# A change to a kernel

A Trainium2 kernel in raw Bass. Each change is traced through the code before it is run; then its result is given, and at the end why.

## The inputs

From the reference program:

~~~python
D_MODEL = 1024
BATCH = 1
SEQ = 512
DEPTH = 1
SSM_WIDTH = 512
SSM_GROUP = 16
SSM_GROUPS = SSM_WIDTH // SSM_GROUP
SSM_STATE = 64
DT_MIN = 0.001
DT_MAX = 0.1
N_HEADS = 8
N_KV_HEADS = 2
HEAD_DIM = 64
Q_PER_KV = N_HEADS // N_KV_HEADS
ATTN_WIDTH = N_HEADS * HEAD_DIM
KV_WIDTH = N_KV_HEADS * HEAD_DIM
WINDOW = 128
BLOCK = 128
SPLITS = (SSM_WIDTH,
          SSM_WIDTH + ATTN_WIDTH,
          SSM_WIDTH + ATTN_WIDTH + KV_WIDTH,
          SSM_WIDTH + ATTN_WIDTH + 2 * KV_WIDTH,
          SSM_WIDTH + ATTN_WIDTH + 2 * KV_WIDTH + D_MODEL)
IN_COLS = SSM_WIDTH + ATTN_WIDTH + 2 * KV_WIDTH + 2 * D_MODEL
N_GROUPS = 4
EXPERTS_PER_GROUP = 4
N_EXPERTS = N_GROUPS * EXPERTS_PER_GROUP
TOP_K = 2
D_EXPERT = 256
EPS = 1e-6
NEG = -1e30
kernel_name = "hybrid_s5_swa_sink_hmoe"
~~~

The reference program's inputs, by name, type and shape:

~~~text
x: float32 [1, 512, 1024]
norm_mix: float32 [1, 1024]
w_in: float32 [1, 1024, 3328]
ssm_lam_re: float32 [1, 32, 64]
ssm_lam_im: float32 [1, 32, 64]
ssm_log_dt: float32 [1, 32]
ssm_b_re: float32 [1, 32, 64, 16]
ssm_b_im: float32 [1, 32, 64, 16]
ssm_c_re: float32 [1, 32, 16, 64]
ssm_c_im: float32 [1, 32, 16, 64]
ssm_d: float32 [1, 512]
w_ssm_glu_val: float32 [1, 512, 1024]
w_ssm_glu_gate: float32 [1, 512, 1024]
q_norm: float32 [1, 64]
k_norm: float32 [1, 64]
attn_sinks: float32 [1, 8]
w_attn_up: float32 [1, 512, 1024]
w_out: float32 [1, 1024, 1024]
norm_ffn: float32 [1, 1024]
w_coarse: float32 [1, 1024, 4]
w_fine: float32 [1, 1024, 16]
w_expert_up: float32 [1, 16, 1024, 512]
w_expert_down: float32 [1, 16, 256, 1024]
~~~

## The kernel

This version passes the check below. Parts that the changes do not touch are left out, as marked.

~~~python
import math
from contextlib import ExitStack
import concourse.bass as bass
from concourse import mybir
F32 = mybir.dt.float32
F32R = mybir.dt.float32r
I32 = mybir.dt.int32
U32 = mybir.dt.uint32
ALU = mybir.AluOpType
ACT = mybir.ActivationFunctionType
AX_X = mybir.AxisListType.X
P = 128
# ... lines 13 to 19 left out
def hybrid_layer(nc, x, norm_mix, w_in, lam_re, lam_im, log_dt, b_re, b_im, c_re, c_im, d_skip,
# ... lines 21 to 24 left out
    TT = SEQ // P
# ... lines 26 to 39 left out
    NG = w_coarse.shape[2]
    NE = w_fine.shape[2]
    EPG = NE // NG
# ... lines 43 to 51 left out
    h2_rows = nc.dram_tensor("h2_rows", [SEQ, D], F32, kind="Internal").ap()
    out_rows = out[0]
    with ExitStack() as ctx:
        def sb(name, shape, dt=F32):
            return ctx.enter_context(nc.sbuf_tensor(name, shape, dt))
        def sem(name):
            return ctx.enter_context(nc.semaphore(name))
# ... lines 59 to 66 left out
        n_front = sum(sizes[name] for name in front)
        arenas = [sb("arena_front", [P, n_front]), sb("arena_back", [P, sum(sizes.values()) - n_front])]
# ... lines 69 to 72 left out
        def part(name, start, size, /, **dims):
            o = at[name] + start
            v = arenas[0][:, o:o + size] if name in front else arenas[1][:, o - n_front:o - n_front + size]
            if dims:
                v = v.rearrange("row (%s) -> row %s" % (" ".join(dims), " ".join(dims)),
                                **{k: d for k, d in list(dims.items())[1:]})
            return v
# ... lines 80 to 136 left out
        x2T = [part("rot", 512 * i, 512, k=4, n=P) for i in range(2)]
# ... lines 138 to 150 left out
        ident = sb("ident", [P, P])
        before = sb("before", [P, P], F32R)
        ones = sb("ones", [P, P], F32R)
        slot_no = sb("slot_no", [P, CAP])
        neg_dist = sb("neg_dist", [P, 2, 2 * P], F32R)
        dist_raw = part("rot", 0, 2 * P)
        slope_eye = rounded("slope_eye", "ga", SLOT - 4 * P, [P, 4, P])
        tok_id = sb("tok_id", [P, TT])
        par_i = sb("par_i", [P, 1], I32)
        par = sb("par", [P, 3])
        half_col = sb("half_col", [P, 16])
        halfpi = sb("halfpi", [P, 1])
        d_col = sb("d_col", [P, CT_])
        qg = sb("qg", [P, 3])
        sink = sb("sink", [P, HEADS])
        ssq = sb("ssq", [P, 3 * TT])
        gain_col = sb("gain_col", [P, DC])
        rstd = sb("rstd", [P, 2 * TT])
        qss = sb("qss", [P, 2 * TT, HEADS])
        qrs = sb("qrs", [P, 2 * TT, HEADS])
        ldt = sb("ldt", [ST, 2, 2])
        prm = sb("prm", [P, 7, ST])
        b_raw = spart("Sre", 0, 512, f=2, s=ST, h=GCH)
        c_raw = spart("Sim", 0, 512, f=2, c=CT_, p=STATE)
        c_exp = part("ga", 0, 1024, f=2, c=CT_, g=2, p=STATE)
        pw = sb("pw", [P, 2, SUB + 1, ST])
        pw_down = sb("pw_down", [P, 2, SUB - 1, ST])
        e1 = sb("e1", [P, 2, 3, ST])
        sc_t = sb("sc_t", [P, 6, ST])
        et = part("rot", 0, 4 * SPC * CH // 2, f=4, s=SPC, n=CH // 2)
# ... lines 181 to 186 stand in the diff
        lg = part("att", 400, GT * EPG, g=GT, e=EPG)
        below = part("att", 480, GT * EPG, g=GT, e=EPG)
        kept = part("att", 560, TT * NE, t=TT, e=NE)
        top = part("att", 624, GT)
        best_group = part("att", 644, TT * NG, t=TT, g=NG)
        both_sums = part("att", 660, 4 * TT, f=4, t=TT)
        chosen = rounded("chosen", "att", 704, [P, TT, NE])
        tg = rounded("tg", "att", 1024, [P, NE, TT, 4])
        pos = sb("pos", [P, NE, TT])
        flag_f = sb("flag_f", [P, 1])
        flag = sb("flag", [1, 1], I32)
        idx_all = sb("idx_all", [P, NE], U32)
        idx_half = sb("idx_half", [P, 2, NE - HALVED], U32)
        gate_all = sb("gate_all", [P, NE])
        idx = sb("idx", [P, 2], U32)
        gate = sb("gate", [P, 1])
# ... lines 203 to 206 left out
        sc = [bank("sc0"), bank("sc1")]
# ... lines 208 to 225 left out
        pj_free = [sem("pj_free0"), sem("pj_free1")]
        tp_free = [sem("tp_free0"), sem("tp_free1")]
        uT_done, u4_loaded = sem("uT_done"), sem("u4_loaded")
        qk_evac, qk_var, qk_rstd, qk_norm = sem("qk_evac"), sem("qk_var"), sem("qk_rstd"), sem("qk_norm")
        v_done, qT_done = sem("v_done"), sem("qT_done")
        gates_done = sem("gates_done")
        sc_full, m_ready, exp_done, p_done = (sem(n) for n in ("sc_full", "m_ready", "exp_done", "p_done"))
        slopes_done = sem("slopes_done")
        sum_ready = sem("sum_ready")
        pT_done, av_done = sem("pT_done"), sem("av_done")
        prm_act, prm_dve = sem("prm_act"), sem("prm_dve")
        rows_done, cexp_done, bbd_done = (sem(n) for n in ("rows_done", "cexp_done", "bbd_done"))
# ... lines 238 to 244 stand in the diff
        x2_done = sem("x2_done")
        n2_done, h2_scaled, h2T_done, lg_full = (sem(n) for n in ("n2_done", "h2_scaled", "h2T_done", "lg_full"))
        h2_stored = [sem(f"h2_stored{t}") for t in range(TT)]
        r_dve, r_act, r_pe = sem("r_dve"), sem("r_act"), sem("r_pe")
        route_done, flag_done = sem("route_done"), sem("flag_done")
        dve_chain, pool_chain = sem("dve_chain"), sem("pool_chain")
        pick_done, idx_full, idx_done = (sem(n) for n in ("pick_done", "idx_full", "idx_done"))
        gathered = [sem("gathered0"), sem("gathered1")]
        x2_stored, y_added = sem("x2_stored"), sem("y_added")
        half_added = [sem("half_added0"), sem("half_added1")]
        xt_full, xt_done, th_done, act_done = (sem(n) for n in ("xt_full", "xt_done", "th_done", "act_done"))
        up_high_done, up_low_done = sem("up_high_done"), sem("up_low_done")
# ... lines 257 to 282 left out
        def uses(order, key):
            n = order.index(key)
# ... lines 285 to 306 left out
        def piece_used(eng, n):
            if n == P_KV:
                eng.wait_ge(pj_full, pj_order.index(("qkv", TT - 1)) + 1)
            elif n < P_Q:
                eng.wait_ge(pj_full, pj_order.index(("u", 2 * (n - P_U) + 1)) + 1)
            elif n < P_G:
                eng.wait_ge(pj_full, pj_order.index(("qkv", 2 * TT - 1)) + 1)
            elif n < P_M:
                eng.wait_ge(pj_full, pj_order.index(("gate", 2 * (n - P_G) + 1)) + 1)
# ... lines 316 to 319 left out
        UNITS = [(hf, t) for hf in range(2) for t in range(TT)]
# ... lines 321 to 331 left out
        def piece_loads(n):
            return sum(16 * (3 if pieces[j][0] == "merge" else 1) for j in range(n % 2, n + 1, 2))
        def split_high(n):
# ... lines 335 to 337 left out
            elif P_Q <= n < P_G:
                nc.scalar.wait_ge(tp_full, tp_order.index(("ct", 1)) + 1)
            elif 2 <= n < P_OUT:
                piece_used(nc.scalar, n - 4 if P_G <= n < P_G + 2 else n - 2)
            z = piece_size(n)
            nc.scalar.activation(w_high[split_place(n)][:, 0:z], raw[n % 2][:, 0:z], ACT.Copy).then_inc(high_done, 1)
        def split_low(eng, n):
            eng.wait_ge(high_done, n + 1)
            z = piece_size(n)
            s = split_place(n)
            eng.tensor_tensor(w_low[s][:, 0:z], raw[n % 2][:, 0:z], w_high[s][:, 0:z].bitcast(F32), ALU.subtract
                              ).then_inc(low_done, 1)
        def all_added(eng):
            eng.wait_ge(y_added, 16 * HALVED)
            for h in range(2):
                eng.wait_ge(half_added[h], 16 * (NE - HALVED))
# ... lines 354 to 359 stand in the diff
            z = piece_size(n)
            pat = "p (%s) -> p %s" % (" ".join(dims), " ".join(dims))
            return [w[split_place(n)][:, 0:z].rearrange(pat, **dims) for w in (w_high, w_low)]
        def zy_parts(dst):
# ... lines 364 to 369 stand in the diff
            return part("att", (m % 2) * 1536, 1536, f=3, t=SEQ)
        def bc(v, shape):
            return v.broadcast_to(shape)
        def h_bank(t, f):
            return (tp, sc)[t % 2][f]
        def qk_part(buf, j, n):
            return buf[j % 2][:, n * (j // 2):n * (j // 2 + 1), :] if j < TT else buf[j % 2][:, 0:HEADS, :]
        block = ctx.enter_context(nc.Block())
        ctx.enter_context(nc.allow_non_contiguous_dma(reason="small parameters"))
        @block.sync
        def _(sp):
            def load_rows(t):
                sp.dma_start(x_in[:, t, :], x[0, t * P:(t + 1) * P, :]).then_inc(x_loaded[t], 16)
            def load_piece(n):
                kind, c0 = pieces[n]
# ... lines 385 to 387 left out
                if kind == "merge":
# ... lines 389 to 391 left out
                else:
                    w = w_in if kind == "in" else w_out
# ... lines 394 to 412 left out
            sp.dma_start(rw[:, :, 0:NG], w_coarse[0].rearrange("(k p) n -> p k n", p=P)).then_inc(small_loaded, 16)
            sp.dma_start(rw[:, :, NG:NG + NE], w_fine[0].rearrange("(k p) n -> p k n", p=P)).then_inc(small_loaded, 16)
# ... lines 415 to 476 left out
        def _(g):
            n_pool = [0]
            def link(ins):
                n_pool[0] += 1
                ins.then_inc(pool_chain, 1)
                g.wait_ge(pool_chain, n_pool[0])
# ... lines 483 to 485 left out
            link(g.memset(ident[:], 0.0))
            g.affine_select(out=ident[:], in_=ident[:], compare_op=ALU.not_equal, fill=1.0, base=0,
# ... lines 488 to 509 left out
            def rotations(c):
                first_rotations(c)
                double_rotations(1, CH // 2)
                g.sem_inc(e_done, 1)
            def first_rotations(c):
                s0 = slice(c * SPC, (c + 1) * SPC)
                if c:
                    g.wait_ge(S_done, c)
# ... lines 518 to 577 left out
            for e in range(NE):
# ... lines 579 to 584 left out
                elif e in LISTS:
                    g.wait_ge(idx_done, LISTS.index(e) + 1)
# ... lines 587 to 591 left out
            with g.If(over > 0):
                all_added(g)
                with g.Fori(0, MORE * NE) as b:
                    g.wait_ge(o_idx, b + 1)
                    g.sem_inc(gather_turn, 1)
# ... lines 597 to 599 left out
                    g.sem_inc(gather_turn, 1)
# ... lines 601 to 603 left out
        def _(act):
# ... lines 605 to 611 left out
            def turned_high(t):
                for f in range(2):
                    act.wait_ge(h_full, 2 * t + f + 1)
                    act.activation(h_high[:, 4 * f:4 * f + 4, t * P:(t + 1) * P], h_bank(t, f)[:].rearrange("p (k n) -> p k n", k=4),
                                   ACT.Copy).then_inc(h_high_done, 1)
            def qk_out(j):
# ... lines 618 to 623 left out
                if j < TT:
                    act.activation(v_tok[:, j, :], pj[b][:, KW:2 * KW], ACT.Copy).then_inc(v_done, 1)
                act.activation(qk_part(qk_raw, j, KVH), pj[b][:, 0:W], ACT.Copy).then_inc(pj_free[b], 1)
# ... lines 627 to 649 left out
            for c in range(CT_):
                n, b, _ = uses(pj_order, ("u", c))
                act.wait_ge(pj_full, n + 1)
                act.activation(uT[:, c].rearrange("p j n -> p n j"), pj[b][:].rearrange("p (n j) -> p n j", j=SUB),
                               ACT.Copy).then_inc(pj_free[b], 1)
                act.wait_ge(pj_free[b], uses(pj_order, ("u", c))[2] + 1)
                act.sem_inc(uT_done, 1)
# ... lines 657 to 664 left out
            act.activation(neg_dist[:, 1, :], neg_dist[:, 0, :].bitcast(F32), ACT.Copy, scale=2.0 ** (-8.0 * 2 / HEADS)
                           ).then_inc(slopes_done, 1)
            for kv in range(KVH):
                for b in range(2):
                    act.activation(slope_eye[:, 2 * kv + b, :], ident[:], ACT.Copy, scale=2.0 ** (-8.0 * (kv * QPK + b + 1) / HEADS)
                                   ).then_inc(slopes_done, 1)
            def high_zy(n, ready, count):
                act.wait_ge(ready, count)
                dst, src = zy_parts(h_high)[n]
                act.activation(dst, src, ACT.Copy).then_inc(zy_high, 1)
# ... lines 675 to 679 left out
            for i in range(2 * DC + 1):
                if i < 2 * DC:
# ... lines 682 to 688 left out
                    act.sem_inc(gates_done, 1)
                    if i == 2 * DC - 1:
                        high_zy(0, z_done, CT_ - 1)
                if i % 4 == 0 and i < 2 * DC:
                    c = i // 4
                    if c:
                        act.wait_ge(bu_full, c)
                    for f in range(2):
                        n, b, _ = uses(tp_order, ("w", c, f))
                        act.wait_ge(tp_full, n + 1)
                        act.activation(w1T[:, f], tp[b][:], ACT.Copy).then_inc(tp_free[b], 1)
                        act.wait_ge(tp_free[b], uses(tp_order, ("w", c, f))[2] + 1)
                        act.sem_inc(w1T_done, 1)
                if i % 4 == 2:
# ... lines 703 to 709 left out
                    for j in range(SUB):
                        ins = act.activation(toep[j * TCH:(j + 1) * TCH, :, j * TCH:], kps[:, :, 0:(SUB - j) * TCH], ACT.Copy)
                        ins.then_inc(toep_done if j < SUB - 1 else tp_free[b], 1)
                    act.wait_ge(tp_free[b], uses(tp_order, ("k", c))[2] + 1)
                    act.sem_inc(toep_done, 1)
                if i == 2 * DC:
                    gelu_parts(CT_ - 1)
                if i % 2 == 0 and i >= 2:
# ... lines 718 to 721 left out
                    act.activation(qT[:, 2 * kv:2 * kv + 2, blk * P:(blk + 1) * P],
                                   pj[b][:, 0:2 * P].rearrange("p (h q) -> p h q", h=2), ACT.Copy).then_inc(pj_free[b], 1)
                    act.wait_ge(pj_free[b], uses(pj_order, ("av", a))[2] + 1)
                    act.sem_inc(av_done, 1)
                    if a == NQ - 1:
                        high_zy(2, av_done, NQ)
                if i % 2 == 0 and i < 2 * DC:
# ... lines 729 to 733 left out
                    for h in range(QPK):
                        act.activation(probs[a % 2][:, h, 0:W], sc[h % 2][:, (h // 2) * 2 * P:(h // 2) * 2 * P + W], ACT.Exp,
# ... lines 736 to 738 left out
                if i % 2 == 0 and i < 2 * DC:
# ... lines 740 to 742 left out
                    for h in range(QPK):
                        act.activation(probs[a % 2][:, h, 0:W], probs[a % 2][:, h, 0:W], ACT.Copy,
# ... lines 745 to 747 left out
                if i % 4 == 3:
                    c = i // 4
                    act.wait_ge(y_full, c + 1)
                    act.activation(tb[0], mb[0][:], ACT.Copy).then_inc(y_evac, 1)
                if i % 2 == 1:
# ... lines 753 to 755 left out
                    for f in range(2 if a >= KVH else 1):
                        n, b, _ = uses(tp_order, ("pt", a, f))
                        act.wait_ge(tp_full, n + 1)
                        act.activation(pT[:, f], tp[b][:], ACT.Copy).then_inc(tp_free[b], 1)
                        act.wait_ge(tp_free[b], uses(tp_order, ("pt", a, f))[2] + 1)
                        act.sem_inc(pT_done, 1)
            high_zy(3, z_done, CT_)
            def merged_high(m):
                act.wait_ge(merged_done, m + 1)
                act.activation(m_high[:, m, :], merge_tmp(m)[:, 1, :], ACT.Copy).then_inc(m_high_done, 1)
            for m in range(DC):
                split_high(P_M + m + 1)
                if m:
                    merged_high(m - 1)
                if m == DC - 1:
                    split_high(P_OUT + 1)
                act.wait_ge(mg_full, 3 * m + 2)
                if m >= 2:
                    act.wait_ge(mg_free, m - 1)
                act.activation(merge_tmp(m)[:, 0, :], merge_banks(m)[0][:], ACT.Tanh, scale=0.25).then_inc(mg_act, 1)
# ... lines 776 to 782 stand in the diff
                act.activation(part("att", u % 2 * 512, 512), x2[:, t, hf * 512:(hf + 1) * 512], ACT.Square, scale=D ** -0.5,
                               accum_out=ssq[:, TT * (1 + hf) + t:TT * (1 + hf) + t + 1]).then_inc(sq_done, 1)
                if hf == 0:
                    continue
                if t >= 2:
                    act.wait_ge(h2_stored[t - 2], 16)
                act.wait_ge(n2_done, 2 * (t + 1))
                act.wait_ge(rstd_done, TT + t + 1)
                act.activation(h2[t % 2], xg[t % 2], ACT.Copy, scale=rstd[:, TT + t:TT + t + 1]).then_inc(h2_scaled, 1)
# ... lines 792 to 797 stand in the diff
                if i >= 3:
                    act.wait_ge(half_used, i - 2)
                act.activation(up_high[i % 3][:], ring[i % NH], ACT.Copy).then_inc(up_high_done, 1)
            def high_rows(e):
                for f in range(2):
                    act.wait_ge(xt_full, e * 2 + (f + 1))
                    act.activation(xt_high[:, 4 * f:4 * f + 4, :], tp[f][:].rearrange("p (k n) -> p k n", k=4),
                                   ACT.Copy).then_inc(xt_high_done, 1)
            def turned_act(e):
                act.wait_ge(at_full, e + 1)
                act.activation(actT[e % 2][:, 1, :], sc[1][:, P:2 * P], ACT.Copy).then_inc(at_done, 1)
                act.activation(at_high[e % 2][:], sc[1][:, 0:P], ACT.Copy).then_inc(at_done, 1)
            def high_down(e):
# ... lines 811 to 813 left out
                act.activation(dn_high[e][:], down[e % 4][:, 0, :], ACT.Copy).then_inc(dn_high_done, 1)
            def rows_out(e):
# ... lines 816 to 821 left out
                for h in range(2):
# ... lines 823 to 825 left out
                    act.activation(y_out[b][:, h * 512:(h + 1) * 512], y_bank(e, h), ACT.Copy,
# ... lines 827 to 856 left out
            with act.If(over > 0):
                all_added(act)
                with act.Fori(0, MORE) as j:
                    with act.Fori(0, NE) as e:
# ... lines 861 to 863 left out
                        act.activation(actT[0], sc[1][:, 0:2 * P].rearrange("p (k n) -> p k n", k=2), ACT.Copy).then_inc(o_atd, 1)
                        act.wait_ge(o_dn, j * NE + e + 2)
                        for h in range(2):
                            act.activation(y_out[0][:, h * 512:(h + 1) * 512], mb[h][:], ACT.Copy,
# ... lines 868 to 870 left out
        def _(v):
# ... lines 872 to 877 left out
            def link(ins):
                mark(ins)
                settle()
# ... lines 881 to 887 left out
            def gained(hf, t):
                if hf == 0 and t == 0:
                    v.wait_ge(ffn_gain_loaded, 16)
                    for n in range(NP - 2, NP):
                        low_ready(v, n)
                if hf == 0 and t >= 2:
                    v.wait_ge(h2_scaled, t - 1)
                cols = slice(hf * 512, (hf + 1) * 512)
                v.wait_ge(x2_done, 2 * (TT * hf + t + 1))
                tt(xg[t % 2][:, cols], x2[:, t, cols], ffn_gain[:, cols], ALU.mult).then_inc(n2_done, 1)
            def variance2(t):
                v.wait_ge(sq_done, TT + TT + t + 1)
                stt(ssq[:, TT + t:TT + t + 1], ssq[:, TT + t:TT + t + 1], EPS, ssq[:, 2 * TT + t:2 * TT + t + 1], ALU.add, ALU.add
# ... lines 901 to 911 stand in the diff
            def row_piece(u, i):
                hf, t = UNITS[u]
                p_ = 2 * hf + i
                xs = x2[:, t, p_ * 256:(p_ + 1) * 256]
                v.wait_ge(pj_full, n_pj + 2 * u + (i + 1 if u in BY_PIECE else 2))
                stt(xs, out_bank(u, i), 0.5, xs, ALU.mult, ALU.add).then_inc(x2_done, 1)
            def mean_var(dst, n):
                ts(dst, dst, 1.0 / n, EPS, ALU.mult, ALU.add).then_inc(var_done, 1)
            def row_variance(t):
                v.wait_ge(sq_done, t + 1)
                mean_var(ssq[:, t:t + 1], D)
            def turned_low(t):
# ... lines 924 to 975 left out
            v.sem_inc(rows_done, 1)
# ... lines 977 to 986 left out
            v.sem_inc(cexp_done, 1)
            def qk_variance(j):
                H = KVH if j < TT else HEADS
                v.wait_ge(qk_evac, j + 1)
                link(v.tensor_reduce(qss[:, j, 0:H], qk_part(qk_sq, j, KVH), AX_X, ALU.add))
# ... lines 992 to 1018 left out
            v.sem_inc(rot_done, 1)
# ... lines 1020 to 1038 left out
            v.sem_inc(bbd_done, 1)
# ... lines 1040 to 1052 left out
            def qk_normalise(j):
# ... lines 1054 to 1064 left out
                v.sem_inc(qk_norm, 1)
            def qk_turned(j):
# ... lines 1067 to 1076 left out
                v.sem_inc(qT_done, 1)
            def input_weights(c):
# ... lines 1079 to 1087 left out
                v.sem_inc(w1_done, 1)
# ... lines 1089 to 1093 left out
            def output_weights(c):
# ... lines 1095 to 1111 left out
                v.sem_inc(cl_done, 1)
            def score_max(a):
# ... lines 1114 to 1117 left out
                for b in range(2):
                    mark(v.tensor_reduce(smx[:, a % 2, 0, b::2], sc[b][:].rearrange("p (h k) -> p h k", h=2)[:, :, 0:W],
                                         AX_X, ALU.max))
# ... lines 1121 to 1126 left out
                st = lambda i: smx[:, a % 2, i, :]
                v.wait_ge(exp_done, (QPK + 1) * (a + 1))
                link(tt(st(4), st(4), st(3), ALU.add))
                v.reciprocal(st(5), st(4)).then_inc(sum_ready, 1)
            def scan_tile(c):
                v.wait_ge(bu_full, c + 1)
                v.wait_ge(e_done, c + 1)
                if c:
                    v.wait_ge(z_done, c)
                X, Y = (mb[i][:].rearrange("p (q n) -> p q n", q=SPC) for i in range(2))
                mark(tt(tb[0], X, Ec, ALU.mult))
                mark(tt(tb[1], Y, Es, ALU.mult))
# ... lines 1139 to 1145 stand in the diff
                for q in range(SPC):
                    dec = bc(prm[:, 4, c * SPC + q:c * SPC + q + 1], [P, CH])
                    mark(v.tensor_tensor_scan(tb[1][:, q, :], dec, tb[0][:, q, :], 0.0, ALU.mult, ALU.add))
                    mark(v.tensor_tensor_scan(tb[3][:, q, :], dec, tb[2][:, q, :], 0.0, ALU.mult, ALU.add))
                settle()
                L = slice(0, CH - 1)
                wr, wi = tb[1][:, :, L], tb[3][:, :, L]
                if c:
                    v.wait_ge(y_full, c)
                mark(tt(tb[0][:, :, L], wr, Ec[:, :, L], ALU.mult))
                mark(tt(tb[2][:, :, L], wi, Es[:, :, L], ALU.mult))
                settle()
# ... lines 1158 to 1164 left out
                v.sem_inc(S_done, 1)
# ... lines 1166 to 1207 left out
            for i in range(2 * DC + 1):
# ... lines 1209 to 1222 left out
                    output_weights(i // 4 + 1)
                if i == 2 * DC - 1:
                    split_low(v, P_M)
                    v.wait_ge(pj_full, pj_order.index(("gate", i)) + 1)
                    v.wait_ge(av_done, NQ - KVH)
                    dst, src = zy_parts(h_high)[1]
                    mark(v.tensor_copy(dst, src))
                    low_zy(0)
            low_zy(3)
            def merged_low(m):
                v.wait_ge(m_high_done, m + 1)
                mark(tt(m_low[:, m, :], merge_tmp(m)[:, 1, :], m_high[:, m, :].bitcast(F32), ALU.subtract))
# ... lines 1235 to 1240 stand in the diff
                t3 = merge_tmp(m)
                split_low(v, P_M + m + 1)
                if m:
                    merged_low(m - 1)
                if m == DC - 1:
                    split_low(v, P_OUT + 1)
                v.wait_ge(mg_act, m + 1)
                v.wait_ge(mg_full, 3 * (m + 1))
                mark(stt(t3[:, 1, :], t3[:, 0, :], 1.0, V[:], ALU.add, ALU.mult))
                mark(stt(t3[:, 2, :], ta_gate[:, m, :], 1.0, A[:], ALU.add, ALU.mult))
                settle()
                v.sem_inc(mg_free, 1)
# ... lines 1253 to 1264 left out
            for u in range(2, 2 * TT - 1):
                hf, t = UNITS[u]
                if hf:
# ... lines 1268 to 1270 left out
                if hf:
                    gained(1, t)
                    variance2(t)
                turned2(u)
            gained(0, TT - 1)
            last = 2 * TT - 1
            row_piece(last, 0)
            turned2_piece(last, 0)
            row_piece(last, 1)
            gained(1, TT - 1)
            turned2_piece(last, 1)
            variance2(TT - 1)
            v.wait_ge(const_ready, 8)
# ... lines 1284 to 1290 stand in the diff
                end = (EPG + 1) * (EPG - 1 - d) + 1
                mark(tt(beats[:, :, EPG * d:EPG * d + end:EPG + 1], first, second, ALU.is_ge))
                mark(tt(beats[:, :, d:d + end:EPG + 1], second, first, ALU.is_gt))
            settle()
            link(v.tensor_reduce(rank.rearrange("p t g e -> p (t g e)"), beats.rearrange("p g (i j) -> p (g i) j", j=EPG), AX_X, ALU.add))
            link(ts(best_group, rank[:, :, 0, :], 0.0, None, ALU.is_equal))
            stt(chosen[:].rearrange("p t (g e) -> p t g e", g=NG), rank[:, :, 1:, :], 2.0,
                bc(best_group.rearrange("p t (g o) -> p t g o", o=1), [P, TT, NG, EPG]), ALU.is_lt, ALU.mult).then_inc(r_pe, 1)
            link(v.tensor_reduce(top, lg, AX_X, ALU.max))
            link(tt(below, lg, bc(top.rearrange("p (g o) -> p g o", o=1), [P, TT * (NG + 1), EPG]), ALU.subtract))
            v.wait_ge(rstd_done, 2 * TT)
            by_tile = below.rearrange("p (t g) e -> p t (g e)", t=TT)
# ... lines 1303 to 1309 stand in the diff
            def pick_list(e):
                if e >= 2:
                    v.wait_ge(idx_full, max(3, e))
                tt(pick[e % 2], bc(slot_no[:].rearrange("p (o n) -> p o n", o=1), [P, TT, CAP]),
                   bc(pos[:, e, :].rearrange("p (t o) -> p t o", o=1), [P, TT, CAP]), ALU.is_equal).then_inc(pick_done, 1)
            def read_lists(k):
                lo, hi = LISTS[k], LISTS[k + 1]
                v.wait_ge(idx_full, hi + 1)
                c0 = list_at(k)
                got = sc[0][:, c0:c0 + 4 * (hi - lo)].rearrange("p (e n) -> p e n", n=4)
                ts(idx_all[:, lo:hi], got[:, :, 0], float(SEQ), None, ALU.add)
                if lo >= HALVED:
                    for h in range(2):
                        ts(idx_half[:, h, lo - HALVED:hi - HALVED], got[:, :, 0], 2.0, float(2 * SEQ + h), ALU.mult, ALU.add)
                v.tensor_reduce(gate_all[:, lo:hi], got[:, :, 2:4], AX_X, ALU.add).then_inc(idx_done, 1)
# ... lines 1325 to 1330 left out
            for e in range(2):
                v.wait_ge(idx_full, e + 1)
                ts(idx_all[:, e:e + 1], sc[e][:, 128:129], float(SEQ), None, ALU.add).then_inc(first_idx, 1)
            v.wait_ge(r_act, 1)
            E4 = below.rearrange("p (t g) e -> p t g e", t=TT)
            mark(v.tensor_reduce(both_sums[:, 0, :], E4[:, :, 0, :], AX_X, ALU.add))
            link(tt(kept.rearrange("p t (g e) -> p t g e", g=NG), E4[:, :, 1:, :],
                    chosen[:].bitcast(F32).rearrange("p t (g e) -> p t g e", g=NG), ALU.mult))
            link(v.tensor_reduce(both_sums[:, 1, :], kept, AX_X, ALU.add))
            link(tt(both_sums[:, 2, :], both_sums[:, 0, :], both_sums[:, 1, :], ALU.mult))
            link(v.reciprocal(both_sums[:, 3, :], both_sums[:, 2, :]))
            link(tt(kept, kept, bc(both_sums[:, 3, :].rearrange("p (t o) -> p t o", o=1), [P, TT, NE]), ALU.mult))
            share = kept.rearrange("p t e -> p e t")
            link(v.tensor_copy(tg[:, :, :, 2], share))
            tt(tg[:, :, :, 3], share, tg[:, :, :, 2].bitcast(F32), ALU.subtract).then_inc(shares_done, 1)
            low_up(0, 0)
            for e in range(LISTS[1], LISTS[2]):
# ... lines 1348 to 1354 stand in the diff
                for f in range(2):
                    v.wait_ge(xt_high_done, e * 2 + (f + 1))
                    fs = (slice(None), slice(4 * f, 4 * f + 4), slice(None))
                    tt(xt_low[fs], tp[f][:].rearrange("p (k n) -> p k n", k=4), xt_high[fs].bitcast(F32),
                       ALU.subtract).then_inc(xt_done, 1)
            def swiglu(e):
                b = e % 2
                v.wait_ge(th_done, e + 1)
                stt(a1_e[b], th_e[b], 1.0, pj[b][:, 0:DE], ALU.add, ALU.mult).then_inc(act_done, 1)
                v.wait_ge(act_done, e * 2 + 1)
                stt(act_e[b], a1_e[b], 0.5, pj[b][:, DE:UP_N], ALU.mult, ALU.mult).then_inc(act_done, 1)
            def low_down(e):
                v.wait_ge(dn_high_done, e + 1)
                tt(dn_low[e % 4][:], down[e % 4][:, 0, :], dn_high[e][:].bitcast(F32), ALU.subtract).then_inc(dn_low_done, 1)
            def low_act(e):
                v.wait_ge(at_done, 2 * (e + 1))
                tt(at_low[e % 2][:], sc[1][:, 0:P], at_high[e % 2][:].bitcast(F32), ALU.subtract).then_inc(at_low_done, 1)
# ... lines 1372 to 1395 left out
            with v.If(over > 0):
                all_added(v)
                with v.Fori(0, MORE) as j:
                    ts(pos[:], pos[:], float(-CAP), None, ALU.add).then_inc(o_pos, 1)
                    v.wait_ge(o_pos, j + 1)
                    v.sem_inc(gather_turn, 1)
                    with v.Fori(0, NE) as e:
# ... lines 1403 to 1406 left out
                        ts(idx[:, 0:1], sc[0][:, 128:129], float(SEQ), None, ALU.add)
                        v.tensor_reduce(gate[:, 0:1], sc[0][:, 130:132], AX_X, ALU.add).then_inc(o_idx, 1)
# ... lines 1409 to 1418 left out
        def _(pe):
# ... lines 1420 to 1429 left out
            def turn_tile(t):
                for f in range(2):
# ... lines 1432 to 1434 left out
                    for k in range(4):
                        ins = pe.transpose(h_bank(t, f)[:, k * P:(k + 1) * P], xn[:, t, (4 * f + k) * P:(4 * f + k + 1) * P], ident[:])
# ... lines 1437 to 1468 left out
            for c in range(CT_):
# ... lines 1470 to 1476 left out
                if c == 0:
                    b = fill(tp_order, tp_free, ("prm",))
                    pe.wait_ge(rows_done, 1)
                    for i, src in enumerate((13, 14, 15, 16, 6, 8, 7)):
                        ins = pe.transpose(tp[b][:, i * ST:(i + 1) * ST], R(src), ident[0:ST, 0:ST])
                    ins.then_inc(tp_full, 1)
                if c == 1:
                    pe.wait_ge(cexp_done, 1)
                    for f in range(2):
                        b = fill(tp_order, tp_free, ("ct", f))
                        for g in range(CT_):
                            ins = pe.transpose(tp[b][:, g * P:(g + 1) * P], c_exp[:, f, g].rearrange("p g s -> p (g s)"), ident[:])
                        ins.then_inc(tp_full, 1)
            def turn_qk(j):
                pe.wait_ge(qk_norm, j + 1)
                b = fill(tp_order, tp_free, ("qkt", j))
                for k in range(KVH if j < TT else HEADS // 2):
                    ins = pe.transpose(tp[b][:, k * P:(k + 1) * P],
                                       qk_part(qk_nrm, j, 2 * KVH)[:, 2 * k:2 * k + 2, :].rearrange("p h d -> p (h d)"), ident[:])
# ... lines 1496 to 1507 left out
            def scores(a):
# ... lines 1509 to 1516 left out
                for b in range(2):
                    pe.matmul(sc[b][:].rearrange("p (h k) -> p h k", h=2)[:, :, 0:W], slope_eye[:, 2 * kv + b, :],
                              neg_dist[:, :, 2 * P - W:], start=True, stop=False, skip_group_check=True)
                for h in range(QPK):
                    hh = kv * QPK + h
                    ps = slice((hh % 2) * HD, (hh % 2) * HD + HD)
                    dst = sc[h % 2][:, (h // 2) * 2 * P:(h // 2) * 2 * P + W]
                    ins = pe.matmul(dst, qT[ps, hh // 2, t0:t0 + P], kT[ps, kv, t0 + P - W:t0 + P], start=False, stop=h >= 2,
                                    skip_group_check=True)
                ins.then_inc(sc_full, 1)
            def turn_probs(a):
                blk = a // KVH
                pe.wait_ge(p_done, QPK * (a + 1))
                for f in range(2 if blk else 1):
                    b = fill(tp_order, tp_free, ("pt", a, f))
                    for h in range(QPK):
                        ins = pe.transpose(tp[b][:, h * P:(h + 1) * P], probs[a % 2][:, h, f * P:(f + 1) * P], ident[:])
                    ins.then_inc(tp_full, 1)
            n_pt = [0]
            def values(a):
                blk, kv = a // KVH, a % KVH
                nf = 2 if blk else 1
                n_pt[0] += nf
                pe.wait_ge(pT_done, n_pt[0])
# ... lines 1541 to 1548 stand in the diff
                ins.then_inc(pj_full, 1)
            def turn_input_weights(c):
                pe.wait_ge(w1_done, c + 1)
                for f in range(2):
                    b = fill(tp_order, tp_free, ("w", c, f))
                    for q in range(SPC):
                        ins = pe.transpose(tp[b][:, q * P:(q + 1) * P], w1[:, f, q].rearrange("p i c -> p (i c)"), ident[:])
                    ins.then_inc(tp_full, 1)
            def own_inputs(c):
                pe.wait_ge(cl_done, c + 1)
                b = fill(tp_order, tp_free, ("k", c))
                for q in range(SPC):
# ... lines 1561 to 1565 left out
            def chunk_inputs(c):
# ... lines 1567 to 1574 left out
                ins.then_inc(bu_full, 1)
            def chunk_outputs(c):
                pe.wait_ge(S_done, c + 1)
                pe.wait_ge(toep_done, SUB * (c + 1))
                yb = mb[0][:].rearrange("p (j c) -> p j c", j=SUB)
                for q in range(SPC):
                    dst = yb[:, :, q * TCH:(q + 1) * TCH]
                    pe.matmul(dst, u4[:, c * SPC + q, :], toep[:, q, :], start=q == 0, stop=False, skip_group_check=True)
                for q in range(SPC):
                    dst = yb[:, :, q * TCH:(q + 1) * TCH]
                    pe.matmul(dst, Sre[:, q, :], CLre[:, q, 1:, :], start=False, stop=False, skip_group_check=True)
                    ins = pe.matmul(dst, Sim[:, q, :], CLim[:, q, 1:, :], start=False, stop=q == SPC - 1, skip_group_check=True)
                ins.then_inc(y_full, 1)
            def turn_outputs(c):
                pe.wait_ge(y_evac, c + 1)
                yt = tb[0].rearrange("p q n -> p (q n)")
                for j in range(SUB):
                    ins = pe.transpose(mb[1][:, j * P:(j + 1) * P], yt[:, j * P:(j + 1) * P], ident[:])
# ... lines 1593 to 1641 left out
                            first=not done).then_inc(mg_full, 1)
            m_hl = (m_high, m_low)
            def turn_rows2(u, i):
                hf, t = UNITS[u]
                pe.wait_ge(x2_done, 2 * u + i + 1)
                if u < 2:
                    pe.wait_ge(tp_free[u], (n_tp + 1 - u) // 2)
                else:
                    pe.wait_ge(h2T_done, 2 * u if u == BY_PIECE[1] and i else 2 * (u - 1))
                for k in range(2):
                    c0 = hf * 512 + (2 * i + k) * P
                    ins = pe.transpose(turned_bank(u, i)[:, k * P:(k + 1) * P], x2[:, t, c0:c0 + P], ident[:])
# ... lines 1654 to 1665 stand in the diff
                tok = slice(t * P, (t + 1) * P)
                for k in ks:
                    if u == 0:
                        pe.wait_ge(m_low_done, k + 1)
                    ins = product(out_bank(u, i), [(both(m_hl, k, tok), both(w, k, slice(None)))], k == 0, k == DC - 1)
                return ins
            def out_pair(u, ks):
                hf, t = UNITS[u]
                tok = slice(t * P, (t + 1) * P)
                w2 = [x.rearrange("p s (k n) -> p s k n", k=DC) for x in out_halves[hf]]
                return product(pj[(u + 1) % 2][:].rearrange("p (s n) -> p s n", s=2),
                               [(both(m_hl, k, tok), both(w2, slice(None), k, slice(None))) for k in ks], ks[0] == 0, ks[-1] == DC - 1)
# ... lines 1678 to 1680 left out
            piece_ready(P_OUT + 1)
            pe.wait_ge(mg_free, DC)
            out_piece(0, 1, range(DC - 1))
            for i in range(2):
                out_piece(0, i, range(DC - 1, DC)).then_inc(pj_full, 1)
            for u in range(1, 2 * TT - 1):
                if u == TT:
                    piece_ready(P_OUT + 2)
                    piece_ready(P_OUT + 3)
                pe.wait_ge(x2_done, max(1, 2 * (u - 1)))
                out_pair(u, first_k)
                for i in range(2):
# ... lines 1693 to 1698 stand in the diff
            for i in range(2):
# ... lines 1700 to 1710 stand in the diff
            for t in range(TT):
                for later in range(t + 1, TT):
                    ins = pe.matmul(sc[0][:, later * NE:(later + 1) * NE], ones[:], chosen[:, t, :], start=False, stop=t == TT - 2)
            ins.then_inc(lg_full, 1)
            for t in range(TT):
                ins = pe.matmul(mb[0][:, 0:NE], ones[:], chosen[:, t, :], start=t == 0, stop=t == TT - 1)
            ins.then_inc(lg_full, 1)
            pe.wait_ge(route_done, 1)
            def place_index(e):
                pe.wait_ge(pick_done, e + 1)
                for t in range(TT):
                    ins = pe.matmul(sc[e][:, 128:130], pick[e][:, t, :], tg[:, e, t, 0:2], start=t == 0, stop=t == TT - 1)
                ins.then_inc(idx_full, 1)
            def place_shares():
                pe.wait_ge(shares_done, 1)
                for e in range(2):
                    for t in range(TT):
                        ins = pe.matmul(sc[0][:, 132 + 2 * e:134 + 2 * e], pick[e][:, t, :], tg[:, e, t, 2:4], start=t == 0, stop=t == TT - 1)
# ... lines 1729 to 1732 left out
            def place_list(e):
                k = sum(e >= lo for lo in LISTS[1:])
                c0 = list_at(k) + 4 * (e - LISTS[k])
                pe.wait_ge(pick_done, e + 1)
                for t in range(TT):
                    ins = pe.matmul(sc[0][:, c0:c0 + 4], pick[e % 2][:, t, :], tg[:, e, t, :], start=t == 0, stop=t == TT - 1)
# ... lines 1739 to 1741 left out
            def turn_rows(e):
                pe.wait_ge(gathered[e % 2], 16 * (e // 2 + 1))
                for f in range(2):
                    if e:
                        pe.wait_ge(xt_done, e * 2 + (f - 1))
                    for k in range(4):
                        ins = pe.transpose(tp[f][:, k * P:(k + 1) * P], row_chunk(xg[e % 2], 4 * f + k), ident[:])
# ... lines 1749 to 1765 left out
            def turn_act(e):
# ... lines 1767 to 1770 left out
                for k in range(2):
                    ins = pe.transpose(sc[1][:, k * P:(k + 1) * P], act_e[e % 2][:, k * P:(k + 1) * P], ident[:])
# ... lines 1773 to 1821 left out
            pe.sem_inc(o_dn, 1)
            pe.wait_ge(flag_done, 1)
            over = pe.value_load(flag[0:1, 0:1], min_val=0, max_val=1)
            with pe.If(over > 0):
                w = whole_up.rearrange("p (k n) -> p k n", k=DC)
                with pe.Fori(0, MORE) as j:
                    with pe.Fori(0, NE) as e:
                        b = j * NE + e
                        pe.wait_ge(o_pick, b + 1)
                        for t in range(TT):
                            ins = pe.matmul(sc[0][:, 128:132], pick[0][:, t, :],
# ... lines 1833 to 1835 left out
                        for k in range(DC):
                            ins = pe.transpose(tp[k // 4][:, (k % 4) * P:(k % 4 + 1) * P], row_chunk(xg[0], k), ident[:])
# ... lines 1838 to 1844 left out
                        for k in range(2):
                            ins = pe.transpose(sc[1][:, k * P:(k + 1) * P], act_e[0][:, k * P:(k + 1) * P], ident[:])
# ... lines 1847 to 1856 left out
def kernel(**inputs):
# ... lines 1858 to 1863 left out
    for name in _INS:
        a = _np.ascontiguousarray(inputs[name])
        arrays[f"in_{name}_dram"] = a
        args.append(nc.dram_tensor(f"in_{name}_dram", a.shape, _mybir.dt.from_np(a.dtype), kind="ExternalInput").ap())
    for i, (shape, dtype) in enumerate(_OUTS):
        dt = _mybir.dt.from_np(_np.dtype(dtype))
        args.append(nc.dram_tensor(f"out_{i}_dram", shape, dt, kind="ExternalOutput").ap())
# ... lines 1871 to 1874 left out
~~~

## The check

Each version is built for the chip and then run in the instruction-level simulator with its race detector on. The run must end, and the outputs must be finite and agree with the reference within bounds. A version can fail by a data race, a semaphore race, a deadlock, NaN or inf, wrong values, a read of memory that it has not written, or a refusal by the build. The simulator fills memory that was never written with NaN and refuses most reads of bytes that still belong to an earlier tile.

## Change 1, to the kernel above

~~~diff
--- before.py
+++ after.py
@@ -181,6 +181,8 @@
         weight_tmp = sb("weight_tmp", [P, SPC, SUB * TCH])
         smx = sb("smx", [P, 2, 6, QPK])
         rw = sb("rw", [P, DC, NG + NE])
+        four_eyes = sb("four_eyes", [P, NG + NE])
+        lgT = [part("v", 256 + P * i, P) for i in range(2)]
         GT = TT * (NG + 1)
         beats = part("att", 0, GT * EPG * EPG, g=GT, n=EPG * EPG)
         rank = part("att", 320, GT * EPG, t=TT, g=NG + 1, e=EPG)
@@ -238,7 +240,8 @@
         rot_done = sem("rot_done")
         e_done = sem("e_done")
         w1_done, w1T_done, cl_done, toep_done = (sem(n) for n in ("w1_done", "w1T_done", "cl_done", "toep_done"))
-        bu_full, bu_read, S_done = sem("bu_full"), sem("bu_read"), sem("S_done")
+        bu_full, S_done = sem("bu_full"), sem("S_done")
+        lg_turned = sem("lg_turned")
         y_full, y_evac, z_full, yv_done = (sem(n) for n in ("y_full", "y_evac", "z_full", "yv_done"))
         z_sq, z_arg, z_th, z_done = (sem(n) for n in ("z_sq", "z_arg", "z_th", "z_done"))
         mg_full, mg_act, mg_free, merged_done = (sem(n) for n in ("mg_full", "mg_act", "mg_free", "merged_done"))
@@ -354,6 +357,8 @@
         def y_bank(e, h):
             return (tp if e == NE - 1 else mb)[h][:]
         LAST_LISTS = len(LISTS) - 3
+        GROUP = P // 4
+        LOGITS = 3 * TT
         def list_at(k):
             return 192 + 8 * k
         def piece_w(n, /, **dims):
@@ -364,6 +369,12 @@
             early = slice(0, SEQ - P)
             return [(dst[:, 0:CT_ - 1, :], zT[:, 0:CT_ - 1, :]), (dst[:, CT_:, early], qT[:, :, early]),
                     (dst[:, CT_:, SEQ - P:], qT[:, :, SEQ - P:]), (dst[:, CT_ - 1, :], zT[:, CT_ - 1, :])]
+        lg_order = [("router", u) for u in range(TT + 1)]
+        for t in range(1, TT):
+            lg_order += [("router", TT + t), ("sum", t - 1)]
+        lg_order += [("sum", TT - 1)]
+        def logits_count(kind, n):
+            return lg_order.index((kind, n)) + 1
         def merge_banks(m):
             return [pj[0], sc[0], mb[0]] if m % 2 == 0 else [pj[1], sc[1], mb[1]]
         def merge_tmp(m):
@@ -776,7 +787,14 @@
             merged_high(DC - 1)
             for n in range(P_OUT + 2, NP):
                 split_high(n)
+            def turned_logits(t):
+                act.wait_ge(lg_full, logits_count("router", TT + t))
+                if t >= 2:
+                    act.wait_ge(lg_full, logits_count("sum", t - 2))
+                act.activation(lgT[t % 2], sc[1][:, t * P:(t + 1) * P], ACT.Copy).then_inc(lg_turned, 1)
             for u, (hf, t) in enumerate(UNITS):
+                if hf and t:
+                    turned_logits(t - 1)
                 act.wait_ge(x2_done, 2 * (u + 1))
                 if u >= 2:
                     act.wait_ge(sq_done, TT + u - 1)
@@ -792,6 +810,8 @@
                 act.wait_ge(h2_scaled, t + 1)
                 act.dma_start(h2_rows[t * P:(t + 1) * P, :], h2[t % 2]).then_inc(h2_stored[t], 16)
                 act.dma_start(out_rows[t * P:(t + 1) * P, :], x2[:, t, :]).then_inc(x2_stored, 16)
+                if t == TT - 1:
+                    turned_logits(t)
             def high_up(e, h):
                 i = 2 * e + h
                 act.wait_ge(ring_loaded[i % NH], 16 * (i // NH + 1))
@@ -901,11 +921,11 @@
                     ).then_inc(var_done, 1)
             def turned2(u):
                 if u >= 2:
-                    v.wait_ge(lg_full, u - 1)
+                    v.wait_ge(lg_full, logits_count("router", u - 2))
                 v.wait_ge(tp_full, n_tp + 2 * u + 2)
                 v.tensor_copy(x2T[u % 2], tp[u % 2][:].rearrange("p (k n) -> p k n", k=4)).then_inc(h2T_done, 2)
             def turned2_piece(u, i):
-                v.wait_ge(lg_full, u - 1)
+                v.wait_ge(lg_full, logits_count("router", u - 2))
                 v.wait_ge(tp_full, n_tp + 2 * u + i + 1)
                 v.tensor_copy(x2T[u % 2][:, 2 * i:2 * i + 2, :], turned_bank(u, i).rearrange("p (k n) -> p k n", k=2)
                               ).then_inc(h2T_done, 1)
@@ -1139,7 +1159,6 @@
                 mark(tt(tb[2], Y, Ec, ALU.mult))
                 mark(tt(tb[3], X, Es, ALU.mult))
                 settle()
-                v.sem_inc(bu_read, 1)
                 mark(tt(tb[0], tb[0], tb[1], ALU.add))
                 mark(tt(tb[2], tb[2], tb[3], ALU.subtract))
                 settle()
@@ -1235,6 +1254,7 @@
                 settle()
                 v.sem_inc(m_low_done, 1)
             link(tt(rw[:], rw[:], bc(gain_col[:].rearrange("p (k o) -> p k o", o=1), [P, DC, NG + NE]), ALU.mult))
+            link(v.tensor_reduce(four_eyes[:], ident[:].rearrange("p (k e) -> p e k", k=4)[:, 0:NG + NE, :], AX_X, ALU.add))
             v.wait_ge(gates_done, 2 * DC)
             for m in range(DC):
                 G, V, A = merge_banks(m)
@@ -1284,7 +1304,7 @@
             for n in range(2):
                 mark(v.tensor_copy(tg[:, :, :, n], bc(tok_id[:, :].rearrange("p (o t) -> p o t", o=1), [P, NE, TT])))
             mark(v.memset(beats[:, :, 0::EPG + 1], 0.0))
-            v.wait_ge(lg_full, 2 * TT)
+            v.wait_ge(lg_full, LOGITS)
             link(v.tensor_copy(lg, sc[0][:, 0:TT * (NG + NE)].rearrange("p (g e) -> p g e", e=EPG)))
             for d in range(1, EPG):
                 first, second = lg[:, :, 0:EPG - d], lg[:, :, d:EPG]
@@ -1303,7 +1323,7 @@
             tt(by_tile, by_tile, bc(rstd[:, TT:2 * TT].rearrange("p (t o) -> p t o", o=1), [P, TT, NG + NE]), ALU.mult
                ).then_inc(r_dve, 1)
             v.wait_ge(r_pe, 1)
-            v.wait_ge(lg_full, 2 * TT + 1)
+            v.wait_ge(lg_full, LOGITS + 1)
             stt(pos[:].rearrange("p e t -> p t e"), chosen[:].bitcast(F32), -AWAY, sc[0][:, 0:TT * NE].rearrange("p (t e) -> p t e", t=TT),
                 ALU.mult, ALU.add).then_inc(route_done, 1)
             v.wait_ge(route_done, 1)
@@ -1348,7 +1368,7 @@
                 pick_list(e)
             v.wait_ge(idx_full, 3)
             v.tensor_reduce(gate_all[:, 0:2], sc[0][:, 132:136].rearrange("p (e n) -> p e n", n=2), AX_X, ALU.add).then_inc(idx_done, 1)
-            v.wait_ge(lg_full, 2 * TT + 2)
+            v.wait_ge(lg_full, LOGITS + 2)
             link(v.tensor_reduce(flag_f[:], mb[0][:, 0:NE], AX_X, ALU.max))
             v.tensor_scalar(flag[0:1, 0:1], flag_f[0:1, 0:1], float(CAP), None, ALU.is_gt).then_inc(flag_done, 1)
             def low_rows(e):
@@ -1541,8 +1561,8 @@
                 pe.wait_ge(v_done, TT)
                 b = fill(pj_order, pj_free, ("av", a))
                 ph = pT.rearrange("p f (a b) q -> p f b a q", b=2)
-                for odd in range(2):
-                    for f in range(nf):
+                for f in range(nf):
+                    for odd in range(2):
                         ins = pe.matmul(pj[b][odd * HD:(odd + 1) * HD, 0:2 * P].rearrange("p (a q) -> p a q", a=2),
                                         v_tok[:, blk - nf + 1 + f, kv * HD:(kv + 1) * HD], ph[:, f, odd],
                                         start=f == 0, stop=f == nf - 1)
@@ -1654,12 +1674,18 @@
                 ins.then_inc(tp_full, 1)
             def router(u):
                 hf, t = UNITS[u]
+                if hf and t:
+                    pe.wait_ge(lg_turned, t)
                 for k in range(4):
                     if k % 2 == 0:
                         pe.wait_ge(h2T_done, 2 * u + k // 2 + 1)
-                    ins = pe.matmul(sc[0][:, t * (NG + NE):(t + 1) * (NG + NE)], x2T[u % 2][:, k, :], rw[:, 4 * hf + k, :],
-                                    start=u == 0 and k == 0, stop=hf == 1 and k == 3, skip_group_check=True)
+                    ins = pe.matmul(sc[1][GROUP * k:GROUP * k + NG + NE, t * P:(t + 1) * P], rw[:, 4 * hf + k, :], x2T[u % 2][:, k, :],
+                                    start=u == 0, stop=hf == 1, skip_group_check=True)
                 ins.then_inc(lg_full, 1)
+            def sum_groups(t):
+                pe.wait_ge(lg_turned, t + 1)
+                pe.matmul(sc[0][:, t * (NG + NE):(t + 1) * (NG + NE)], lgT[t % 2], four_eyes[:], start=True, stop=True, skip_group_check=True
+                          ).then_inc(lg_full, 1)
             def out_piece(u, i, ks):
                 hf, t = UNITS[u]
                 w = piece_w(P_OUT + 2 * hf + i, k=DC, n=256)
@@ -1693,6 +1719,8 @@
                     turn_rows2(u - 1, i)
                 out_pair(u, last_k).then_inc(pj_full, 2)
                 router(u - 1)
+                if u > TT + 1:
+                    sum_groups(u - TT - 2)
             u = 2 * TT - 1
             pe.wait_ge(x2_done, 2 * (u - 1))
             out_piece(u, 0, first_k)
@@ -1700,11 +1728,14 @@
                 turn_rows2(u - 1, i)
             out_piece(u, 0, last_k).then_inc(pj_full, 1)
             router(u - 1)
+            sum_groups(TT - 3)
             out_piece(u, 1, first_k)
             turn_rows2(u, 0)
             out_piece(u, 1, last_k).then_inc(pj_full, 1)
             turn_rows2(u, 1)
             router(u)
+            for t in range(TT - 2, TT):
+                sum_groups(t)
             pe.wait_ge(r_pe, 1)
             pe.wait_ge(const_ready, 8)
             pe.matmul(sc[0][:, 0:TT * NE], before[:], chosen[:].rearrange("p t e -> p (t e)"), start=True, stop=False)
~~~

### Trace

1. The hunks, in order.
- New SBUF `four_eyes` [128, 20]; `lgT[i]` are views of "v" at words 256–383 and 384–511.
- Semaphore `bu_read` goes and `lg_turned` comes.
- `GROUP` = 32, `LOGITS` = 12.
- `lg_order` and `logits_count` number the `lg_full` increments.
- ScalarE `turned_logits(t)` copies `sc[1][:, t*128:(t+1)*128]` to `lgT[t % 2]`; it is called at u = 5, 6, 7 and after the last tile.
- The `lg_full` waits in `turned2` and `turned2_piece` are renumbered.
- `v.sem_inc(bu_read, 1)` is removed.
- A VectorE reduce fills `four_eyes` from `ident`.
- Three later `lg_full` waits become 12, 13, 14.
- `values` swaps the `odd` and `f` loops.
- `router` now writes `sc[1]`, quadrant k, with operands swapped; `sum_groups(t)` writes `sc[0]`.
- `sum_groups` is called four times.

2. Sizes. TT = 4, NG + NE = 20, DC = 8. `UNITS` gives u = 0..3 as hf 0 and u = 4..7 as hf 1, with t = u % 4.

3. Does `lg_order` match the TensorE order? The list reads r0..r4 (counts 1–5), r5 = 6, s0 = 7, r6 = 8, s1 = 9, r7 = 10, s2 = 11, s3 = 12. The loop u = 1..6 issues r0..r5, and `u > TT + 1` holds only at u = 6, giving s0. Then come `router(6)`, `sum_groups(1)`, `router(7)`, s2, s3. The orders agree. `LOGITS` = 12 is s3, and the two counting groups bring 13 and 14. `turned2(7)` pieces wait for r5 = 6 and `turned2(6)` for r4 = 5, the last readers of the same `x2T` buffer.

4. Do the new waits form a cycle? `turned_logits(t - 1)` at u = 4 + t waits for r(3 + t), which needs `h2T_done` of unit u − 1. At u = 5 it waits for r4, issued in TensorE trip u = 5 after `out_pair(5)`; r4 has no `lg_turned` wait since t = 0. `turned2(4)` follows `variance2(0)`, whose square comes from ScalarE u = 4, ahead of the new wait. r5 needs `lg_turned` ≥ 1 and `turned2(5)`, which follows `variance2(1)`, fed by ScalarE u = 5, which needs r4 and `x2_done` ≥ 12. At u = 7 ScalarE waits for r6 and s0; r6 needs `turned2(6)`, fed by ScalarE u = 6. r7 needs `lg_turned` ≥ 3, given at the start of u = 7. `turned_logits(3)` waits for counts 10 and 9; `variance2(3)` does not depend on s2 or s3. Every wait points backward.

5. Bank `sc[1]` between engines. r(4 + t) waits `lg_turned` ≥ t, so the copy of t − 1 is complete before the write. The copy of t waits for r(4 + t), and the next TensorE write to the bank waits for that copy. Before r0, the merge reads of `sc[1]` are closed by `pe.wait_ge(mg_free, DC)`. After r7, s3 waits `lg_turned` ≥ 4 and later `sc[1]` writers follow it. The definitions of `out_bank` and `turned_bank` are left out, so whether either names `sc[1]` for the `BY_PIECE` units cannot be stated.

6. Accumulation in `router`. At u = 0 each k has `start=True` on partitions 32k..32k+19. The Trainium skill, "PSUM — Partial Sum Buffer", states that a starting matmul clears the bits of the whole bank only on the quadrants it writes, and that a non-starting one overwrites where the bit is clear. So r0 clears all four quadrants; r1..r3 overwrite columns 128..511; r4..r7 add onto set bits. Quadrant k holds chunk k plus chunk 4 + k. The shapes are lhsT [128, 20], rhs [128, 128], out [20, 128], starting at partitions 0, 32, 64, 96.

7. Partitions 20–31 of each quadrant. The routers never write them, yet `turned_logits` copies all 128 partitions. Were they written earlier? `merge_banks(m)` uses `sc[1]` for odd m, read as `V[:]` whole into `t3[:, 1, :]` of [128, 512], so the full bank holds finite merge values. Raw `bank("sc1")` is one tensor throughout, so the read is under the name that wrote it.

8. `four_eyes`. `"p (k e) -> p e k"` with k = 4 gives e = 32; element [p, e] sums `ident[p, 32k + e]`, which is 1 when p % 32 = e, for e < 20. Rows with p % 32 ≥ 20 are zero, so the finite leftovers of step 7 contribute zero. `sum_groups` yields out[token, e] = Σₖ lgT[32k + e, token], the full logit, in [128, 20]. Ordering: VectorE links the reduce before the merge loop, then increments `mg_free`, which TensorE waits on. `ident` was written by GpSimd; VectorE has earlier consumed banks filled by transposes that read `ident`, so the write precedes this read transitively.

9. `sum_groups` in `sc[0]`. Each is a single matmul with `start=True`; it clears bits but leaves columns of earlier t intact, and nothing accumulates. VectorE reads columns 0–79 after count 12. Both operands are plain fp32, as `x2T` and `rw` were.

10. `lgT` reuse. The copy of t ≥ 2 waits for s(t − 2), the reader of that buffer: counts 7 and 9. s(t) waits `lg_turned` ≥ t + 1. The earlier tenant of "v": `v_tok` holds 4 × 128 words and is read by `values`, whose completion ScalarE saw through `pj_full` before `av_done`. The size of "v" and its other tenants (lines 59–136) are left out. The FP32R typing of those bytes is also unseen; the write is a fresh fp32 one, read as fp32.

11. The swapped loops in `values`. The order for nf = 2 is (f0, odd0, start), (f0, odd1, start), (f1, odd0), (f1, odd1). Group odd 0 covers partitions 0–63, quadrants 0–1; odd 1 covers 64–127, quadrants 2–3. The second start leaves the first group's bits alone, so the sums are right. These matmuls carry no `skip_group_check`, while two groups are now open in one bank. The groups share no zero region, which the same skill page calls independent; what the group check covers, the Trainium skill does not say. `ins` is still the last matmul, so `pj_full` rises once as before.

12. `bu_read`. The diff removes the declaration and the one increment, and no hunk removes a wait, so no wait on it existed; otherwise the name would remain undefined in unchanged lines, which the printed lines do not show. The semaphore count is unchanged.

13. Weighing. Counts, accumulation and ordering all close on printed lines. The riskiest new access is the ScalarE read of `sc[1]` between router writes, closed by `pe.wait_ge(lg_turned, t)` and the `logits_count("router", TT + t)` wait. Open points rest on unseen lines (the banks behind `out_bank` and `turned_bank`, the tenants of "v") and on the group check on the interleaved `values` matmuls. The forecast is a pass.

Verdict before the run: it passes the check (chance of passing: 66 in 100).

### Result

The version passed the check. It also gave the right result on a Trainium2 chip.

## Why change 1 passed

A near version failed with a data race:

~~~text
PsumBankConflict: PSUM bank conflict (core 0): PE WRITE(sc1) and the earlier Activation READ(sc1) both use PSUM bank 5, partitions 0-31, and nothing orders them: the earlier instruction is Activation instruction #250 and engine PE is only synchronized with Activation instructions through #249.
Prior Instruction I-1579 : ACT Activation wait:S[lg_full]>=5 out=[dt.float32@arena_back_set+17664:[[29952, 128], [1, 128]]] in=[dt.float32@sc1_set:[[512, 128], [1, 128]], 0, 1, 0] func=ActivationFunctionType.Copy  update:S[lg_turned]++1
[cut]
~~~

From that version to this one:

~~~diff
--- before.py
+++ after.py
@@ -794,4 +794,6 @@
                 act.activation(lgT[t % 2], sc[1][:, t * P:(t + 1) * P], ACT.Copy).then_inc(lg_turned, 1)
             for u, (hf, t) in enumerate(UNITS):
+                if hf and t:
+                    turned_logits(t - 1)
                 act.wait_ge(x2_done, 2 * (u + 1))
                 if u >= 2:
@@ -801,6 +803,4 @@
                 if hf == 0:
                     continue
-                if t:
-                    turned_logits(t - 1)
                 if t >= 2:
                     act.wait_ge(h2_stored[t - 2], 16)
@@ -1675,4 +1675,6 @@
             def router(u):
                 hf, t = UNITS[u]
+                if hf and t:
+                    pe.wait_ge(lg_turned, t)
                 for k in range(4):
                     if k % 2 == 0:
~~~

`router` now writes `sc[1]` while ScalarE's `turned_logits` reads the same bank. The columns differ: the copy for t = 0 reads 0–127, `router(5)` writes 128–255. The Trainium skill, "PSUM — Partial Sum Buffer", states that two engines in one bank and quadrant collide even on disjoint columns, so the guard goes by bank; the message applies the same rule.

The guard is `pe.wait_ge(lg_turned, t)` in `router`: the write for tile t waits for the copy of tile t − 1. The near version lacks it. Its message names I-1579, which waits `lg_full` ≥ 5 and reads 128 columns of `sc1`, so it is `turned_logits(0)`. The TensorE write is not named in the part of the message shown; it is likely `router(5)` with k = 0, which writes partitions 0–19.

There the copy stood after the Square of unit 5. `router(5)` was tied to ScalarE, on the printed lines, only through `h2T_done`, `variance2(1)` and that Square, which fits "only synchronized with Activation instructions through #249", one short of #250. The passing version also moves the copy ahead of that Square. Either edit alone: not run. The skill states that such a collision ends with status 1004 and wrong reads on trn2.

The trace in hindsight. The forecast was right. Step 5 named the guard: "r(4 + t) waits `lg_turned` ≥ t" is the line the near version lacks, and one of the two edits between the versions. The counts of step 3 recount: r4 = 5, r5 = 6, s0 = 7, s1 = 9, r7 = 10, s3 = 12. Steps 4, 5, 8, 10 and 12 rested partly on left-out lines: the VectorE loop body, `out_bank` and `turned_bank`, the order after the `ident` write, the tenants of "v" and `bu_read`; step 11 left the group check open. The simulator pass shows no race on those banks or on "v" and no refusal of the interleaved `values` groups; the chip run gave the right result.

To carry over. When a change makes TensorE write successive column ranges of one PSUM bank that another engine reads between the writes, check that each write waits on the completion of the previous read of that bank and quadrant, even where the columns are disjoint.
